# A change to a kernel

A Trainium2 kernel in Tile for eight cores. Each change is traced through the code before it is run; then its result is given, and at the end why.

## The inputs

From the reference program:

~~~python
D_MODEL = 1024
BATCH = 1
SEQ = 512
DEPTH = 2
GRID_W = 64
CTX_LEN = 256
N_MIXERS = 2
N_HEADS = 16
HEAD_DIM = D_MODEL // N_HEADS
NA_KH = 8
NA_KW = 16
SWA_KV_HEADS = 4
SWA_GROUP = N_HEADS // SWA_KV_HEADS
SWA_WINDOW = 128
SWA_BLOCK = 128
D_FF = 4 * D_MODEL
ROPE_BASE = 10000.0
NORM_EPS = 1e-6
NEG_INF = -1e30
N_NA_LAYERS = (DEPTH + 1) // 2
N_SWA_LAYERS = DEPTH // 2
kernel_name = "hybrid_natten_swa_prefix_dit"
_drawn_inputs = setup_float32
def setup_float32(seed: int = 0) -> dict:
    key = jax.random.key(0)
    ks = jax.random.split(key, 24)
    f = jnp.float32
    d = D_MODEL
    kv_w = SWA_KV_HEADS * HEAD_DIM
    def nrm(k, shape, scale):
        return jax.random.normal(k, shape, f) * scale
    return {
        "x": nrm(ks[0], (BATCH, SEQ, d), 1.0),
        "c": nrm(ks[1], (BATCH, d), 1.0),
        "ctx": nrm(ks[2], (BATCH, CTX_LEN, d), 1.0),
        "c_ctx": nrm(ks[3], (d,), 1.0),
        "ada_w": nrm(ks[4], (DEPTH, d, 6 * d), 0.5 * d ** -0.5),
        "ada_b": nrm(ks[5], (DEPTH, 6 * d), 0.02),
        "g_mix": 1.0 + nrm(ks[6], (DEPTH, d), 0.02),
        "g_mlp": 1.0 + nrm(ks[7], (DEPTH, d), 0.02),
        "mlp_w1": nrm(ks[8], (DEPTH, d, D_FF), d ** -0.5),
        "mlp_w2": nrm(ks[9], (DEPTH, D_FF, d), D_FF ** -0.5),
        "na_wqkv": nrm(ks[10], (N_NA_LAYERS, d, 3 * d), d ** -0.5),
        "na_q_gain": 1.0 + nrm(ks[11], (N_NA_LAYERS, HEAD_DIM), 0.02),
        "na_k_gain": 1.0 + nrm(ks[12], (N_NA_LAYERS, HEAD_DIM), 0.02),
        "na_rpb": nrm(ks[13], (N_NA_LAYERS, N_HEADS, 2 * NA_KH - 1, 2 * NA_KW - 1), 0.1),
        "na_wo": nrm(ks[14], (N_NA_LAYERS, d, d), d ** -0.5),
        "swa_wqkv": nrm(ks[15], (N_SWA_LAYERS, d, d + 2 * kv_w), d ** -0.5),
        "swa_q_gain": 1.0 + nrm(ks[16], (N_SWA_LAYERS, HEAD_DIM), 0.02),
        "swa_k_gain": 1.0 + nrm(ks[17], (N_SWA_LAYERS, HEAD_DIM), 0.02),
        "swa_sink": nrm(ks[18], (N_SWA_LAYERS, N_HEADS), 0.5),
        "swa_wo": nrm(ks[19], (N_SWA_LAYERS, d, d), d ** -0.5),
    }
def setup_float32(seed=0):
    import zlib
    import numpy as np
    out = dict(_drawn_inputs(seed))
    spreads = {}
    factors = {'g_mix': 8.0,
     'g_mlp': 4.422,
     'na_q_gain': 8.0,
     'na_k_gain': 8.0,
     'na_rpb': 8.0,
     'swa_q_gain': 8.0,
     'swa_k_gain': 8.0,
     'swa_sink': 8.0}
    for name, (base, spread) in spreads.items():
        noise = np.random.default_rng([zlib.crc32(name.encode()), seed]).standard_normal(out[name].shape)
        drawn = base * np.exp(spread * noise) if base else spread * noise
        out[name] = __import__('jax').numpy.asarray(drawn.astype(out[name].dtype))
    for name, factor in factors.items():
        out[name] = (out[name] * factor).astype(out[name].dtype)
    return out
def setup_inputs():
    return {k: jnp.asarray(v).astype(jnp.bfloat16) for k, v in setup_float32(0).items()}
~~~

## The kernel

This version passes the check below.

~~~python
import numpy as np
import ml_dtypes
from concourse import mybir
import concourse.bass as bass
BF = mybir.dt.bfloat16
F32 = mybir.dt.float32
FR = mybir.dt.float32r
I32 = mybir.dt.int32
AF = mybir.ActivationFunctionType
ALU = mybir.AluOpType
AX = mybir.AxisListType
G8 = [list(range(8))]
ALL = ("core_a", "core_b", "hbm")
EPS = 1e-6
NEG = -1e30
MAGIC = 1597463007
def input_shard_spec():
    return {
        "c": (None, ALL),
        "c_ctx": (ALL,),
        "ada_w": (None, ALL, None),
        "na_rpb": (None, ALL, None, None),
        "na_wo": (None, None, ALL),
        "swa_wo": (None, None, ALL),
        "swa_sink": (None, ALL),
        "mlp_w1": (None, None, ALL),
        "mlp_w2": (None, ALL, None),
    }
def _consts():
    ident = np.eye(128, dtype=np.float32)
    rev = ident[::-1].copy()
    kc = np.arange(32)[None, :, None]
    p = np.arange(128)[::-1]
    ci = (p // 8)[:, None, None]
    m = np.zeros((128, 3, 32, 8), np.float32)
    for t, (c0, k0) in enumerate(((0, 0), (16, 8), (48, 32))):
        c = c0 + ci
        cs = np.clip(c - 8, 0, 48)
        kk = k0 + kc
        ok = (kk >= cs) & (kk < cs + 16)
        m[:, t] = np.broadcast_to(np.where(ok, 0.0, NEG), (128, 32, 8))
    q = np.arange(128)[:, None]
    k = np.arange(128)[None, :]
    lo = np.where(k >= q, 0.0, NEG)
    up = np.where(k <= q, 0.0, NEG)
    big = np.concatenate([ident, rev, lo, up, m.reshape(128, -1)], 1)
    t = np.arange(512)
    t = (t % 8) * 64 + t // 8
    row, col = (t // 64).astype(np.float32), (t % 64).astype(np.float32)
    inv = 10000.0 ** (-np.arange(16, dtype=np.float32) / 16)
    ang = np.stack([row[:, None] * inv, col[:, None] * inv], 1).astype(np.float32)
    cos, sin = np.cos(ang), np.sin(ang)
    c2 = np.stack([cos, cos], 2).reshape(4, 128, 64)
    s2 = np.stack([-sin, sin], 2).reshape(4, 128, 64)
    rope = np.stack([c2, s2], 0).transpose(2, 0, 1, 3).reshape(128, 512)
    return big.astype(ml_dtypes.bfloat16), rope.astype(np.float32)
def kernel(tc, ins, outs):
    nc = tc.nc
    V, S, P, T = nc.vector, nc.scalar, nc.gpsimd, nc.tensor
    out = outs[0]
    pid = nc.sync.partition_id()
    big_np, rope_np = _consts()
    big_d = nc.inline_tensor(big_np, name="kbig")
    rope_d = nc.inline_tensor(rope_np, name="krope")
    from contextlib import ExitStack
    with ExitStack() as es:
        ET = mybir.EngineType
        es.enter_context(tc.manual_schedule(engines={ET.PE, ET.Activation, ET.DVE}))
        pool = es.enter_context(tc.sbuf_pool(name="sb", bufs=1))
        work = es.enter_context(tc.sbuf_pool(name="wk", bufs=2))
        psp = es.enter_context(tc.psum_pool(name="ps", bufs=4))
        pss = es.enter_context(tc.psum_pool(name="pS", bufs=2))
        cnt = [0]
        def sb(shape, dt, name=None):
            cnt[0] += 1
            return pool.tile(shape, dt, name=name or f"t{cnt[0]}")
        def wk(shape, dt, tag, bufs=2):
            cnt[0] += 1
            return work.tile(shape, dt, name=f"w{cnt[0]}", tag=tag, bufs=bufs)
        def tg(shape, dt, tag):
            cnt[0] += 1
            return pool.tile(shape, dt, name=f"g{cnt[0]}", tag=tag)
        def ps(shape, dt=F32):
            cnt[0] += 1
            return psp.tile(shape, dt, name=f"p{cnt[0]}", tag="ps")
        def psS(dt=F32):
            cnt[0] += 1
            return pss.tile([128, 1024], dt, name=f"s{cnt[0]}", tag="S")
        narrow = [False]
        def aux():
            return ps([128, 512]) if narrow[0] else psS()
        def after(inst, dep):
            tc.add_manual_dep(inst.ins, dep.ins.name, mybir.DependencyInfo(
                mybir.DependencyClass.Sync, mybir.DependencyReason.DATA), reason="load order")
        def bcast(dst, src, pat, stream, kind="repeat"):
            with tc.collective(replica_groups=G8, shared_outs=[dst], sems=1, stream=stream) as cc:
                (recv,) = cc.sems
                inc = cc.remote_dma_broadcast_einops(dst, src, remote_sem=recv, **{kind: pat})
                return cc.wait_inc(recv, inc, acquire=[dst])
        AGP = "R p f -> S p R f"
        A2AP = "R p S f -> S p R f"
        ada_b, g_mix, g_mlp = ins["ada_b"], ins["g_mix"], ins["g_mlp"]
        ppid = nc.gpsimd.partition_id()
        big = sb([128, 512 + 768], BF, "big")
        idb, rev = big[:, 0:128], big[:, 128:256]
        mlo, mup = big[:, 256:384], big[:, 384:512]
        vc = sb([2, 128], BF, "vc")
        vecA = sb([24, 128], BF, "vecA")
        vec = sb([18, 128], BF, "vec")
        adaw0 = tg([128, 6144], BF, "adaw")
        wq0 = sb([128, 8, 384], BF, "wq0")
        xt = {c: tg([128, 2, 1024], BF, "re" + c) for c in "CAB"}
        nc.sync.dma_start(out=vc[0:1, :], in_=ins["c"][:, :])
        nc.scalar.dma_start(out=vc[1:2, :], in_=ins["c_ctx"][:].rearrange("(a f) -> a f", a=1))
        nc.sync.dma_start(out=adaw0[:, 0:2048], in_=ins["ada_w"][0, :, 0:2048])
        nc.scalar.dma_start(out=big[:, 0:256], in_=big_d[:, 0:256])
        nc.scalar.dma_start(out=vecA[0:16, :], in_=ada_b[0, 0:2048].rearrange("(a f) -> a f", f=128))
        nc.scalar.dma_start(out=vecA[16:24, :], in_=g_mix[0, :].rearrange("(a f) -> a f", f=128))
        P.dma_start(out=vec[0:12, :], in_=ada_b[:, :].rearrange("i (j s f) -> s (i j) f", s=8, f=128)[bass.ds(ppid, 1)].rearrange("o r f -> (o r) f"))
        P.dma_start(out=vec[12:14, :], in_=g_mix[:, :].rearrange("i (s f) -> s i f", s=8)[bass.ds(ppid, 1)].rearrange("o r f -> (o r) f"))
        P.dma_start(out=vec[14:16, :], in_=g_mlp[:, :].rearrange("i (s f) -> s i f", s=8)[bass.ds(ppid, 1)].rearrange("o r f -> (o r) f"))
        for row, nm in ((16, "na_q_gain"), (17, "na_k_gain")):
            for hh in range(2):
                P.dma_start(out=vec[row:row + 1, hh * 64:hh * 64 + 64], in_=ins[nm][:, :])
        nc.sync.dma_start(out=xt["C"][:], in_=ins["ctx"][0].rearrange("(j p) f -> p j f", p=128))
        def wq_load(m):
            return nc.sync.dma_start(out=wq0[:, :, m * 128:m * 128 + 128],
                                     in_=ins["na_wqkv"][0].rearrange("(k p) f -> p k f", p=128)[:, :, bass.ds(pid * 128 + m * 1024, 128)])
        wq_load(0)
        wq_load(1)
        onesc = sb([128, 1], BF, "onesc")
        V.memset(onesc[:], 1.0)
        onesr = sb([1, 128], BF, "onesr")
        V.memset(onesr[:], 1.0)
        idr = sb([128, 128], FR, "idr")
        V.tensor_copy(idr[:], idb)
        epst = sb([128, 1], F32, "epst")
        V.memset(epst[:], EPS)
        vps = ps([128, 2], BF)
        T.transpose(vps[:], vc[:], idb[0:2, 0:2])
        sil = sb([128, 2], F32, "sil")
        S.activation(sil[:], vps[:], AF.Silu)
        S.preload_act_table_set("natural_log_exp_and_others")
        s4 = sb([128, 4], BF, "s4")
        V.tensor_copy(s4[:, 0:2], sil[:])
        V.tensor_tensor(s4[:, 2:4], sil[:], s4[:, 0:2], ALU.subtract)
        pm = ps([128, 16, 4])
        for i in range(16):
            T.matmul(pm[:, i, :], adaw0[:, i * 128:i * 128 + 128], s4[:], start=True, stop=True)
        part0 = sb([128, 16, 2], F32, "part0")
        p0 = V.tensor_reduce(part0[:], pm[:].rearrange("p i (e v) -> p i v e", e=2), AX.X, ALU.add)
        part0G = sb([128, 8, 32], F32, "part0G")
        p0g = bcast(part0G[:], part0[:].rearrange("p i v -> p (i v)"), AGP, "m")
        after(wq_load(2), p0)
        for i, c in enumerate("AB"):
            xv = ins["x"][0].rearrange("(r c) f -> c r f", c=64)
            for j in range(2):
                c0 = i * 32 + j * 16
                nc.sync.dma_start(out=xt[c][:, j, :], in_=xv[c0:c0 + 16])
        X = sb([128, 2, 272], BF, "X")
        P.memset(X[:], 0.0)
        for c in range(16):
            src = bass.AP(ins["na_rpb"], 0, [[31, 8], [465, 2], [1, 248]])
            nc.sync.dma_start(out=X[c * 8:c * 8 + 8, :, 16 - c:264 - c], in_=src)
        nc.sync.dma_start(out=big[:, 256:], in_=big_d[:, 256:])
        sinkr = sb([1, 2], BF, "sinkr")
        nc.sync.dma_start(out=sinkr[:], in_=ins["swa_sink"][:, :])
        gb = sb([128, 2, 64], BF, "gb")
        nc.sync.dma_start(out=gb[:, 0, :], in_=ins["swa_q_gain"][0, :].partition_broadcast(128))
        nc.sync.dma_start(out=gb[:, 1, :], in_=ins["swa_k_gain"][0, :].partition_broadcast(128))
        rope = sb([128, 2, 4, 64], F32, "rope")
        nc.sync.dma_start(out=rope[:].rearrange("p a b c -> p (a b c)"), in_=rope_d[:, :])
        chain = [p0g, p0g]
        def chained(inst, depth=2):
            after(inst, chain[-depth])
            chain.append(inst)
        chained(nc.sync.dma_start(out=adaw0[:, 2048:4096], in_=ins["ada_w"][0, :, 2048:4096]))
        chained(nc.sync.dma_start(out=adaw0[:, 4096:6144], in_=ins["ada_w"][0, :, 4096:6144]))
        wo, w1, w2 = {}, {}, {}
        def load_layer(i):
            depth = 2 - i
            wo[i] = sb([128, 8, 128], BF)
            w1[i] = sb([128, 8, 512], BF) if i == 0 else tg([128, 8, 512], BF, "whi0")
            w2[i] = sb([128, 4, 1024], BF) if i == 0 else tg([128, 4, 1024], BF, "whi1")
            chained(nc.sync.dma_start(out=wo[i][:], in_=ins["na_wo" if i == 0 else "swa_wo"][0].rearrange("(k p) f -> p k f", p=128)), depth)
            w1v = ins["mlp_w1"][i].rearrange("(k p) f -> p k f", p=128)
            w2v = ins["mlp_w2"][i].rearrange("(k p) f -> p k f", p=128)
            for q in range(2):
                chained(nc.sync.dma_start(out=w1[i][:, q * 4:q * 4 + 4, :], in_=w1v[:, q * 4:q * 4 + 4, :]), depth)
            for q in range(2):
                chained(nc.sync.dma_start(out=w2[i][:, q * 2:q * 2 + 2, :], in_=w2v[:, q * 2:q * 2 + 2, :]), depth)
        load_layer(0)
        uG = {"C": tg([128, 8, 256], BF, "ugC"), "L": tg([128, 8, 512], BF, "ugL")}
        ms0 = {"C": sb([128, 2], F32), "L": sb([128, 4], F32)}
        def x_in(c, key, t0, g, ev):
            pt = psS(BF)
            for e in range(2):
                for j in range(2):
                    T.transpose(pt[:, e * 256 + j * 128:e * 256 + j * 128 + 128], xt[c][:, j, (g * 2 + e) * 128:(g * 2 + e) * 128 + 128], idb)
            dst = uG[key][:, g * 2:g * 2 + 2, t0 * 128:t0 * 128 + 256]
            src = pt[:, 0:512].rearrange("p (e t) -> p e t", e=2)
            if ev is V:
                V.tensor_copy(dst, src)
            else:
                S.copy(dst, src)
        def x_sq(c, key, t0):
            for j in range(2):
                sq = wk([128, 1024], BF, "sq", 1)
                S.activation(sq[:], xt[c][:, j, :], AF.Square, accum_out=ms0[key][:, t0 + j:t0 + j + 1])
        SQ = {}
        def ssq_send(c):
            pq = aux()[:, 0:2]
            for j in range(2):
                T.matmul(pq[:, j:j + 1], SQ[c][:, j * 128:j * 128 + 128], onesc[:], start=True, stop=True)
            def post():
                own_ = sb([128, 2], F32)
                V.tensor_copy(own_[:], pq)
                allq = sb([128, 8, 2], F32)
                bcast(allq[:], own_[:], AGP, "q" + c)
                QQ[c] = allq
            return post
        def stats_a(ms, nt, v):
            epsms = sb([128, nt], F32)
            V.tensor_scalar(epsms[:], ms[:], EPS / 1024, EPS * EPS, ALU.mult, ALU.add)
            ln = sb([128, nt], F32)
            S.activation(ln[:], ms[:], AF.Ln, bias=epst[:], scale=1.0 / 1024)
            st2 = sb([128, nt, 2], BF)
            P.memset(st2[:], 0.0)
            S.activation(st2[:, :, v], ln[:], AF.Exp, scale=0.5)
            rstd = sb([128, nt], F32)
            S.activation(rstd[:], ln[:], AF.Exp, scale=-0.5)
            r2 = sb([128, nt], FR)
            S.activation(r2[:], ln[:], AF.Exp, scale=-1.0)
            return dict(nt=nt, rstd=rstd, r2=r2, epsms=epsms, st2=st2)
        def stats_b(st, keep=0):
            nt = st["nt"]
            pr = aux()
            for j in range(nt):
                T.matmul(pr[0:2, j * 128:j * 128 + 128], st["st2"][:, j, :], idb, start=True, stop=True)
            for _ in range(keep):
                T.matmul(pr[:, 512:768], idb, big[:, 0:256], start=True, stop=True)
            rows = sb([2, nt * 128], BF)
            st["rows"] = rows
            return lambda: S.copy(rows[:], pr[0:2, 0:nt * 128])
        def st_a(c):
            ms = sb([128, 2], F32)
            V.tensor_reduce(ms[:], QQ[c][:].rearrange("p r j -> p j r"), AX.X, ALU.add)
            ST[c] = stats_a(ms, 2, VV[c])
        def st_b(c, keep=0):
            return stats_b(ST[c], keep)
        QQ, ST = {}, {}
        VV = {"C": 1, "A": 0, "B": 0}
        sx = {}
        for g in range(4):
            x_in("C", "C", 0, g, V)
        x_sq("C", "C", 0)
        vps = psS(BF)
        T.transpose(vps[:, 0:24], vecA[:], idb[0:24, 0:24])
        vA = sb([128, 24], F32, "vA")
        V.tensor_copy(vA[:], vps[:, 0:24])
        mod0 = sb([128, 2, 8, 2], F32, "mod0")
        V.tensor_reduce(mod0[:].rearrange("p j s v -> p (j s v)"), part0G[:].rearrange("p r f -> p f r"), AX.X, ALU.add)
        V.tensor_tensor(mod0[:], mod0[:], vA[:, 0:16].rearrange("p (j s) -> p j s", j=2).unsqueeze(3).to_broadcast([128, 2, 8, 2]), ALU.add)
        a0 = sb([128, 8, 2], F32, "a0")
        V.scalar_tensor_tensor(a0[:], mod0[:, 1], 1.0, vA[:, 16:24].unsqueeze(2).to_broadcast([128, 8, 2]), ALU.add, ALU.mult)
        sh0 = sb([128, 8, 2], BF, "sh0")
        V.tensor_copy(sh0[:], mod0[:, 0])
        def brow(shG, w, width):
            pb = aux()
            for k in range(8):
                T.matmul(pb[0:2, 0:width], shG[:, k, :], w[:, k, :], start=(k == 0), stop=(k == 7))
            r = sb([2, width], BF)
            return r, lambda: S.copy(r[:], pb[0:2, 0:width])
        def do(f):
            p = f()
            if p:
                p()
        whi, wlo = {}, {}
        def fold(v):
            whi[v] = tg([128, 8, 384], BF, f"whi{v}")
            wlo[v] = tg([128, 8, 256], BF, f"wlo{v}")
            for k in range(8):
                if v == 1 and k % 2 == 0:
                    S.activation(whi[v][:, k, :], wq0[:, k, :], AF.Copy, scale=a0[:, k, v:v + 1])
                else:
                    V.tensor_scalar(whi[v][:, k, :], wq0[:, k, :], a0[:, k, v:v + 1], None, ALU.mult)
        def fold_lo(v):
            for k in range(8):
                V.scalar_tensor_tensor(wlo[v][:, k, :], wq0[:, k, 0:256], a0[:, k, v:v + 1], whi[v][:, k, 0:256], ALU.mult, ALU.subtract)
        fold(1)
        fold_lo(1)
        fold(0)
        own = {}
        def own_mods(layer, adaw, js, stream):
            nm = len(js)
            pmS = aux()
            pm = pmS[:, 0:32 * nm].rearrange("p (s m v) -> p s m v", s=8, m=nm)
            for s in range(8):
                for mi, j in enumerate(js):
                    c0 = j * 1024 + s * 128
                    T.matmul(pm[:, s, mi, :], adaw[:, c0:c0 + 128], s4[:], start=True, stop=True)
            part = sb([128, 8, nm * 2], F32)
            V.tensor_reduce(part[:].rearrange("p s (m v) -> p s m v", v=2), pm.rearrange("p s m (e v) -> p s m v e", e=2), AX.X, ALU.add)
            rec = sb([128, 8, nm * 2], F32)
            bcast(rec[:], part[:], A2AP, stream, kind="rearrange")
            return rec
        def own_mods2(layer, rec, js):
            vT = vBT[:]
            nm = len(js)
            md = sb([128, nm, 2], F32)
            V.tensor_reduce(md[:].rearrange("p m v -> p (m v)"), rec[:].rearrange("p r f -> p f r"), AX.X, ALU.add)
            V.tensor_tensor(md[:], md[:], vT[:, layer * 6 + js[0]:layer * 6 + js[-1] + 1].unsqueeze(2).to_broadcast([128, nm, 2]), ALU.add)
            for mi, j in enumerate(js):
                own[layer, j] = md[:, mi, :]
        def amul(layer, j, grow):
            a = sb([128, 2], F32)
            V.tensor_scalar(a[:], own[layer, j], 1.0, vBT[:, grow - 24:grow - 23], ALU.add, ALU.mult)
            return a
        def gather_sh(lst, stream):
            n = len(lst)
            s_ = sb([128, n, 2], F32)
            for i, (l, j) in enumerate(lst):
                V.tensor_copy(s_[:, i, :], own[l, j])
            g = sb([128, 8, n * 2], F32)
            bcast(g[:], s_[:].rearrange("p n v -> p (n v)"), AGP, stream)
            return g
        def gather_sh2(g, n):
            res = []
            for i in range(n):
                b = sb([128, 8, 2], BF)
                V.tensor_copy(b[:], g[:, :, i * 2:i * 2 + 2])
                res.append(b)
            return res
        gqk = sb([128, 1], F32, "gqk")
        vBT = sb([128, 18], F32, "vBT")
        def vec_t():
            vps = psS(BF)
            T.transpose(vps[:, 0:18], vec[:], idb[0:18, 0:18])
            V.tensor_copy(vBT[:], vps[:, 0:18])
            V.scalar_tensor_tensor(gqk[:], vBT[:, 16:17], 0.125, vBT[:, 17:18], ALU.mult, ALU.mult)
        def warm(n):
            w = aux()
            for _ in range(n):
                T.matmul(w[:, 0:256], idb, big[:, 0:256], start=True, stop=True)
        QB = {}
        qT = {"C": sb([128, 256], FR, "qTC"), "L": tg([128, 512], FR, "qTL")}
        kT = {"C": tg([128, 256], FR, "kTC"), "L": tg([128, 512], FR, "kTL")}
        Vt = {("C", j): sb([128, 128], BF) for j in range(2)}
        Vt.update({("L", j): sb([128, 128], BF) for j in range(4)})
        Vs = [sb([128, 128], BF) for _ in range(3)]
        def qkv0_hi(c, v, tiles, zs, ks):
            for k in ks:
                for z, j in zip(zs, tiles):
                    T.matmul(z[:], uG[c][:, k, j * 128:j * 128 + 128], whi[v][:, k, :], start=(k == 0), stop=False)
        def qkv0_lo(c, v, tiles, zs, ks):
            for k in ks:
                for z, j in zip(zs, tiles):
                    T.matmul(z[:, 0:256], uG[c][:, k, j * 128:j * 128 + 128], wlo[v][:, k, :], start=False, stop=False)
        def qkv0_b(c, zs, tiles):
            st = sx[c]
            for i, j in enumerate(tiles):
                T.matmul(zs[i][:], st["rows"][:, j * 128:j * 128 + 128], b0[:], start=False, stop=True)
        def qkv0_fin(c, zs, tiles, late=False):
            st = sx[c]
            nt = len(tiles)
            ss = wk([128, nt, 4], F32, f"ss{nt}")
            ln = wk([128, nt, 4], F32, f"ln{nt}")
            rq = wk([128, nt * 4], F32, f"rq{nt}")
            for i, j in enumerate(tiles):
                sq = wk([128, 256], F32, "qsq")
                S.activation(sq[:], zs[i][:, 0:256], AF.Square)
                V.tensor_reduce(ss[:, i, :], sq[:].rearrange("p (h d) -> p h d", h=4), AX.X, ALU.add)
            for i, j in enumerate(tiles):
                S.activation(ln[:, i, :], ss[:, i, :], AF.Ln, bias=st["epsms"][:, j:j + 1], scale=1.0 / 64)
            S.activation(rq[:], ln[:].rearrange("p a b -> p (a b)"), AF.Exp, scale=-0.5)
            def post():
                qns = []
                for i, j in enumerate(tiles):
                    qn = wk([128, 256], FR, "qn", 4)
                    qns.append(qn)
                    V.tensor_tensor(qn[:].rearrange("p (h d) -> p h d", h=4), zs[i][:, 0:256].rearrange("p (h d) -> p h d", h=4),
                                    rq[:, i * 4:i * 4 + 4].unsqueeze(2).to_broadcast([128, 4, 64]), ALU.mult)
                for i, j in enumerate(tiles):
                    S.activation(Vt[c, j][:], zs[i][:, 256:384], AF.Copy, scale=st["rstd"][:, j:j + 1])
                QB["q"] = qns
                return qns
            return post if late else post()
        def qkv0_tr(c, qns, tiles):
            pt = aux()
            for i, qn in enumerate(qns):
                T.matmul(pt[:, i * 128:i * 128 + 128], qn[:, 0:128], idr[:], start=True, stop=True)
                T.matmul(pt[:, 256 + i * 128:384 + i * 128], qn[:, 128:256], idr[:], start=True, stop=True)
            tok = slice(tiles[0] * 128, tiles[0] * 128 + 256)
            def post():
                S.activation(qT[c][:, tok], pt[:, 0:256], AF.Copy, scale=gqk[:])
                V.tensor_copy(kT[c][:, tok], pt[:, 256:512])
            return post
        ucnt = [0]
        class Unit:
            def __init__(self, smm, n, vts, po, hh, post, o=0):
                self.o = o
                self.smm, self.n, self.vts, self.po, self.hh, self.post = smm, n, vts, po, hh, post
                self.i = ucnt[0]
                ucnt[0] += 1
            def s(self):
                self.sp = psS()
                self.smm(self.sp)
            def mx(self):
                self.nm = wk([128, 1], F32, "nm", 4)
                V.reduce_max(self.nm[:], self.sp[:, self.o:self.o + self.n], AX.X, negate=True)
                self.pr = wk([128, 641], BF, "pr", 3)
                self.l = wk([128, 1], F32, "l", 4)
                S.activation(self.pr[:, 0:self.n], self.sp[:, self.o:self.o + self.n], AF.Exp, bias=self.nm[:], accum_out=self.l[:])
            def norm(self):
                w = len(self.vts) * 128
                V.reciprocal(self.l[:], self.l[:])
                self.pn = wk([128, 640], BF, "pn", 3)
                V.tensor_scalar(self.pn[:, 0:w], self.pr[:, 0:w], self.l[:], None, ALU.mult)
            def tr(self):
                w = len(self.vts) * 128
                tp = ps([128, w], BF)
                for t in range(len(self.vts)):
                    T.transpose(tp[:, t * 128:t * 128 + 128], self.pn[:, t * 128:t * 128 + 128], idb)
                self.PT = wk([128, 640], BF, "PT", 4)
                if self.i % 4:
                    S.copy(self.PT[:, 0:w], tp[:])
                else:
                    V.tensor_copy(self.PT[:, 0:w], tp[:])
            def pv(self):
                hh = self.hh
                if hh == 0:
                    self.po.append(ps([128, 128]))
                po = self.po[0]
                for t, vt in enumerate(self.vts):
                    T.matmul(po[hh * 64:hh * 64 + 64, :], vt, self.PT[:, t * 128:t * 128 + 128], start=(t == 0), stop=(t == len(self.vts) - 1))
        def run_units(us, fills, lag):
            n = len(us)
            narrow[0] = True
            us[0].s()
            later = []
            for i in range(n + lag):
                if i + 1 < n:
                    us[i + 1].s()
                if i < n:
                    us[i].mx()
                j = i - lag
                if 0 <= j < n:
                    us[j].pv()
                if 0 <= i - 1 < n:
                    us[i - 1].norm()
                    us[i - 1].tr()
                if 0 <= j < n and us[j].post:
                    us[j].post(us[j].po[0])
                for p in later:
                    p()
                narrow[0] = i + 1 < n
                later = [p for p in [f() for f in fills.get(i, ())] if p]
            for p in later:
                p()
            narrow[0] = False
        oT = {c: sb([128, 256], BF, "oT" + c) for c in "CAB"}
        oG = {}
        def ag_o(c):
            oG[c] = tg([128, 8, 256], BF, "re" + c)
            bcast(oG[c][:], oT[c][:], AGP, c)
        def ev_o(c, b, last):
            def f(po):
                V.tensor_copy(oT[c][:, b * 128:b * 128 + 128], po[:])
                if last:
                    ag_o(c)
            return f
        def units_ctx():
            us = []
            for b in range(2):
                po = []
                for hh in range(2):
                    hs = slice(hh * 64, hh * 64 + 64)
                    def smm(sp, hs=hs, b=b):
                        T.matmul(sp[:, 0:256], qT["C"][hs, b * 128:b * 128 + 128], kT["C"][hs, :], start=True, stop=True)
                    us.append(Unit(smm, 256, [Vt["C", j][:, hs] for j in range(2)], po, hh, ev_o("C", b, b == 1) if hh else None))
            return us
        def units_lat():
            us = []
            for b in range(4):
                w0 = (0, 64, 192, 256)[b]
                vl = ((Vt["L", 0], Vt["L", 1]), (Vs[0], Vs[1]), (Vs[1], Vs[2]), (Vt["L", 2], Vt["L", 3]))[b]
                po = []
                for hh in range(2):
                    hs = slice(hh * 64, hh * 64 + 64)
                    def smm(sp, hs=hs, b=b, hh=hh, w0=w0):
                        q = qT["L"][hs, b * 128:b * 128 + 128]
                        T.matmul(sp[:, 0:256], rev, Bt[:, hh, (0, 1, 1, 2)[b], :], start=True, stop=False)
                        T.matmul(sp[:, 0:256], q, kT["L"][hs, w0:w0 + 256], start=False, stop=True)
                        T.matmul(sp[:, 256:512], q, kT["C"][hs, :], start=True, stop=True)
                    us.append(Unit(smm, 512, [t[:, hs] for t in (*vl, Vt["C", 0], Vt["C", 1])], po, hh,
                                   ev_o("AB"[b // 2], b % 2, b % 2 == 1) if hh else None))
            return us
        warm(10)
        zC = [ps([128, 384]) for _ in range(2)]
        qkv0_hi("C", 1, (0, 1), zC, range(8))
        for g in range(4):
            qkv0_lo("C", 1, (0, 1), zC, (2 * g, 2 * g + 1))
            x_in("A", "L", 0, g, S)
        sx["C"] = stats_a(ms0["C"], 2, 1)
        do(lambda: stats_b(sx["C"]))
        b0, cp = brow(sh0, wq0, 384)
        cp()
        fold_lo(0)
        zA = [ps([128, 384]) for _ in range(2)]
        for g in range(4):
            qkv0_hi("L", 0, (0, 1), zA, (2 * g, 2 * g + 1))
            if g == 0:
                qkv0_b("C", zC, (0, 1))
                x_sq("A", "L", 0)
            x_in("B", "L", 2, g, V)
        x_sq("B", "L", 2)
        qnC = qkv0_fin("C", zC, (0, 1))
        xTo = {"C": sb([128, 256], BF, "xTC"), "L": sb([128, 512], BF, "xTL")}
        P.dma_start(out=xTo["C"][:].unsqueeze(1), in_=uG["C"][:, bass.ds(ppid, 1), :])
        P.dma_start(out=xTo["L"][:].unsqueeze(1), in_=uG["L"][:, bass.ds(ppid, 1), :])
        qkv0_lo("L", 0, (0, 1), zA, range(8))
        sx["L"] = stats_a(ms0["L"], 4, 0)
        vec_t()
        zB = [ps([128, 384]) for _ in range(2)]
        HB = lambda ks: qkv0_hi("L", 0, (2, 3), zB, ks)
        LB = lambda ks: (lambda: qkv0_lo("L", 0, (2, 3), zB, ks))
        HB(range(0, 2))
        do(lambda: qkv0_tr("C", qnC, (0, 1)))
        HB(range(2, 4))
        do(lambda: stats_b(sx["L"]))
        HB(range(4, 6))
        qkv0_b("L", zA, (0, 1))
        HB(range(6, 8))
        qnA = qkv0_fin("L", zA, (0, 1))
        def fin_b():
            qkv0_b("L", zB, (2, 3))
            return qkv0_fin("L", zB, (2, 3), True)
        def tr_b():
            do(lambda: qkv0_tr("L", QB["q"], (2, 3)))
            for i, s_ in enumerate((64, 192, 320)):
                a, b = s_ // 128, s_ // 128 + 1
                P.tensor_copy(Vs[i][0:64, :], Vt["L", a][64:128, :])
                P.tensor_copy(Vs[i][64:128, :], Vt["L", b][0:64, :])
        def mods_0():
            QB["rec"] = own_mods(0, adaw0, [2, 3, 4, 5], "m")
        Bt = sb([128, 2, 3, 256], BF, "Bt")
        for hh in range(2):
            for t, base in ((0, 16), (1, 8), (2, 0)):
                xv = bass.AP(X[:].tensor, X[:, hh, base:base + 1].offset, [list(X[:].ap[0]), [1, 32], [31, 8]])
                P.tensor_tensor(Bt[:, hh, t, :].rearrange("p (k r) -> p k r", r=8), xv,
                                big[:, 512 + t * 256:768 + t * 256].rearrange("p (k r) -> p k r", r=8), ALU.add)
        a_mlp0, g0, sh_m0 = [None], [None], [None]
        def mods0_a():
            own_mods2(0, QB["rec"], [2, 3, 4, 5])
            a_mlp0[0] = amul(0, 4, 38)
            g0[0] = gather_sh([(0, 3)], "m")
        def mods0_b():
            sh_m0[0] = gather_sh2(g0[0], 1)[0]
        hin = {"C": xTo["C"][:], "A": xTo["L"][:, 0:256], "B": xTo["L"][:, 256:512]}
        H, HID, PART, REC, T2 = {}, {}, {}, {}, {}
        def put_u(c, u):
            g = tg([128, 8, 256], BF, "ug" + c)
            bcast(g[:], u[:], AGP, c)
            uG[c] = g
        def put_sq(c, hn):
            SQ[c] = wk([128, 256], BF, "sqs", 3)
            S.activation(SQ[c][:], hn, AF.Square)
        def send_u(c, hn, a, v):
            u = tg([128, 256], BF, "us" + c)
            S.activation(u[:], hn, AF.Copy, scale=a[:, v:v + 1])
            put_u(c, u)
            put_sq(c, hn)
        GA = {}
        def wo_u(c, layer, a):
            v = VV[c]
            if layer not in GA:
                GA[layer] = sb([128, 2], F32)
                V.tensor_tensor(GA[layer][:], own[layer, 2], a[:], ALU.mult)
            ha = wk([128, 256], F32, "ha")
            S.activation(ha[:], hin[c], AF.Copy, scale=a[:, v:v + 1])
            py = ps([128, 256])
            for r in range(8):
                T.matmul(py[:], wo[layer][:, r, :], oG[c][:, r, :], start=(r == 0), stop=(r == 7))
            def post():
                u = tg([128, 256], BF, "us" + c)
                V.scalar_tensor_tensor(u[:], py[:], GA[layer][:, v:v + 1], ha[:], ALU.mult, ALU.add)
                put_u(c, u)
                hn = sb([128, 256], F32)
                V.scalar_tensor_tensor(hn[:], py[:], own[layer, 2][:, v:v + 1], hin[c], ALU.mult, ALU.add)
                H[c] = hn
                put_sq(c, hn[:])
            return post
        PZ = {}
        def mlp1_k(c, layer, ms):
            for m in ms:
                if m % 2 == 0:
                    PZ[c] = ps([128, 512])
                pz = PZ[c, m] = PZ[c][:, m % 2 * 256:m % 2 * 256 + 256]
                ms_ = slice(m * 128, m * 128 + 128)
                for k in range(8):
                    T.matmul(pz, w1[layer][:, k, ms_], uG[c][:, k, :], start=(k == 0 and m % 2 == 0), stop=False)
        def mlp1_b(c, layer, brows, ms):
            if c not in HID or HID[c][1] != layer:
                HID[c] = (tg([128, 4, 256], BF, "hi" + c), layer)
            hid = HID[c][0]
            for m in ms:
                T.matmul(PZ[c, m], brows[:, m * 128:m * 128 + 128], ST[c]["rows"][:], start=False, stop=(m % 2 == 1))
            def post():
                for m in ms:
                    rl = wk([128, 256], F32, "rl", 3)
                    S.activation(rl[:], PZ[c, m], AF.Relu)
                    V.tensor_tensor(hid[:, m, :], rl[:], rl[:], ALU.mult)
            return post
        def mlp1(c, layer, brows, ms):
            mlp1_k(c, layer, ms)
            return mlp1_b(c, layer, brows, ms)
        def mlp2(c, layer, s2s):
            hid = HID[c][0]
            if 0 in s2s:
                PART[c] = tg([128, 8, 256], BF, "ug" + c)
            part = PART[c]
            for s2 in s2s:
                pz = ps([128, 512])
                for e in range(2):
                    s_ = s2 * 2 + e
                    for m in range(4):
                        T.matmul(pz[:, e * 256:e * 256 + 256], w2[layer][:, m, s_ * 128:s_ * 128 + 128], hid[:, m, :], start=(m == 0), stop=(m == 3))
                dst = part[:, s2 * 2:s2 * 2 + 2, :].rearrange("p s f -> p (s f)")
                if s2 % 2:
                    V.tensor_copy(dst, pz[:])
                else:
                    S.copy(dst, pz[:])
        def a2a(c, layer):
            rec = tg([128, 8, 256], BF, "re" + c)
            bcast(rec[:], PART[c][:], A2AP, c, kind="rearrange")
            REC[c] = rec
            pr2 = psS()
            for j in range(2):
                T.matmul(pr2[:, j * 128:j * 128 + 128], ST[c]["r2"][:, j:j + 1].to_broadcast([128, 128]), idr[:], start=True, stop=True)
            t2 = tg([128, 256], F32, "t2" + c)
            S.activation(t2[:], pr2[:, 0:256], AF.Copy, scale=own[layer, 5][:, VV[c]:VV[c] + 1])
            T2[c] = t2
        def red_mm(c, wide=False):
            py = psS()[:, 0:256] if wide else ps([128, 256])[:]
            for r in range(8):
                T.matmul(py, idb, REC[c][:, r, :], start=(r == 0), stop=(r == 7))
            return py
        def red(c):
            py = red_mm(c)
            tmp = wk([128, 256], F32, "rt", 3)
            V.tensor_tensor(tmp[:], py, T2[c][:], ALU.mult)
            return tmp
        bm = {}
        def bm0():
            bm[0], cp = brow(sh_m0[0], w1[0], 512)
            return cp
        mods_0()
        run_units(units_ctx() + units_lat(), {
            0: [LB(range(8)), lambda: do(lambda: qkv0_tr("L", qnA, (0, 1))), lambda: warm(12)],
            1: [fin_b, lambda: warm(5)],
            2: [lambda: warm(4)],
            3: [tr_b, lambda: warm(4)],
            4: [mods0_a, lambda: warm(4)],
            5: [lambda: warm(4)],
            6: [lambda: warm(4)],
            7: [mods0_b, lambda: wo_u("C", 0, a_mlp0[0])],
            8: [bm0],
            9: [lambda: ssq_send("C"), lambda: warm(4)],
            10: [lambda: mlp1_k("C", 0, (0,))],
            11: [lambda: st_a("C"), lambda: mlp1_k("C", 0, (1,))],
            12: [lambda: do(lambda: wo_u("A", 0, a_mlp0[0])), lambda: st_b("C")],
            13: [lambda: mlp1_b("C", 0, bm[0], (0, 1)), lambda: mlp1("C", 0, bm[0], (2, 3))],
        }, 2)
        a_mlp0 = a_mlp0[0]
        adaw1 = tg([128, 6144], BF, "adaw")
        wq1 = tg([128, 8, 256], BF, "wlo1")
        for q in range(3):
            chained(nc.sync.dma_start(out=adaw1[:, q * 2048:q * 2048 + 2048], in_=ins["ada_w"][1, :, q * 2048:q * 2048 + 2048]), 1)
        wv = ins["swa_wqkv"][0].rearrange("(k p) f -> p k f", p=128)
        chained(nc.sync.dma_start(out=wq1[:, :, 0:128], in_=wv[:, :, bass.ds(pid * 128, 128)]), 1)
        nc.sync.dma_start(out=wq1[:, :, 128:192], in_=wv[:, :, bass.ds((pid // 2) * 64 + 1024, 64)])
        nc.sync.dma_start(out=wq1[:, :, 192:256], in_=wv[:, :, bass.ds((pid // 2) * 64 + 1280, 64)])
        load_layer(1)
        do(lambda: wo_u("B", 0, a_mlp0))
        mlp2("C", 0, (0, 1))
        do(lambda: ssq_send("A"))
        mlp2("C", 0, (2, 3))
        a2a("C", 0)
        st_a("A")
        mlp1_k("A", 0, (0,))
        do(lambda: st_b("A"))
        mlp1_k("A", 0, (1,))
        do(lambda: mlp1_b("A", 0, bm[0], (0, 1)))
        do(lambda: ssq_send("B"))
        do(lambda: mlp1("A", 0, bm[0], (2, 3)))
        gbq = sb([128, 2, 64], F32, "gbq")
        P.tensor_scalar(gbq[:, 0, :], gb[:, 0, :], 0.125, None, ALU.mult)
        P.tensor_copy(gbq[:, 1, :], gb[:, 1, :])
        rA = sb([128, 4, 3, 64], F32, "rA")
        rB = sb([128, 4, 3, 64], F32, "rB")
        gsw = gbq[:].rearrange("p g (a s f) -> p g a s f", a=2, s=2)
        for j in range(4):
            for h_ in range(3):
                P.tensor_tensor(rA[:, j, h_], gbq[:, h_ // 2], rope[:, 0, j], ALU.mult)
                for s_ in range(2):
                    P.tensor_tensor(rB[:, j, h_].rearrange("p (a s f) -> p a s f", a=2, s=2)[:, :, s_, :],
                                    gsw[:, h_ // 2, :, 1 - s_, :],
                                    rope[:, 1, j].rearrange("p (a s f) -> p a s f", a=2, s=2)[:, :, s_, :], ALU.mult)
        h1 = sb([128, 512], F32, "h1")
        h1v = h1[:].rearrange("p (r c) -> p r c", r=8)
        HP = {}
        def h_pre(c):
            ha = wk([128, 256], F32, "ha")
            S.activation(ha[:], H[c][:], AF.Copy, scale=a_mix1[:, 0:1])
            t2a = wk([128, 256], F32, "t2a")
            S.activation(t2a[:], T2[c][:], AF.Copy, scale=a_mix1[:, 0:1])
            HP[c] = ha, t2a
        def h_next(c, ci):
            ha, t2a = HP[c]
            py = red_mm(c, c == "B")
            tu = wk([128, 256], F32, "rt", 3)
            V.tensor_tensor(tu[:], py, t2a[:], ALU.mult)
            u = tg([128, 256], BF, "us" + c)
            V.tensor_tensor(u[:], tu[:], ha[:], ALU.add)
            g = tg([128, 8, 256], BF, "ug" + c)
            bcast(g[:], u[:], AGP, c)
            uG[c] = g
            t_ = wk([128, 256], F32, "rt", 3)
            V.tensor_tensor(t_[:], py, T2[c][:], ALU.mult)
            hn = wk([128, 256], F32, "hn1")
            V.tensor_tensor(hn[:], t_[:], H[c][:], ALU.add)
            SQ[c] = wk([128, 256], BF, "sqs", 3)
            S.activation(SQ[c][:], hn[:], AF.Square)
            P.tensor_copy(h1v[:, :, ci * 32:ci * 32 + 32], hn[:].rearrange("p (c r) -> p r c", r=8))
        rec1 = own_mods(1, adaw1, [0, 1, 2, 3, 4, 5], "m")
        st_a("B")
        mlp2("A", 0, (0, 1))
        tC = red("C")
        hC = sb([128, 256], F32, "hC1")
        V.tensor_tensor(hC[:], tC[:], H["C"][:], ALU.add)
        mlp2("A", 0, (2, 3))
        a2a("A", 0)
        mlp1_k("B", 0, (0,))
        do(lambda: st_b("B"))
        mlp1_k("B", 0, (1,))
        do(lambda: mlp1_b("B", 0, bm[0], (0, 1)))
        own_mods2(1, rec1, [0, 1, 2, 3, 4, 5])
        a_mix1 = amul(1, 1, 37)
        a_mlp1 = amul(1, 4, 39)
        g1 = gather_sh([(1, 0), (1, 3)], "m")
        send_u("C", hC[:], a_mix1, 1)
        do(lambda: mlp1("B", 0, bm[0], (2, 3)))
        do(lambda: ssq_send("C"))
        h_pre("A")
        h_next("A", 0)
        mlp2("B", 0, (0, 1))
        st_a("C")
        do(lambda: ssq_send("A"))
        mlp2("B", 0, (2, 3))
        a2a("B", 0)
        sh_q1, sh_m1 = gather_sh2(g1, 2)
        q1T = tg([128, 512], FR, "qTL")
        k1T = tg([128, 512], FR, "kTL")
        v1T = sb([64, 512], BF, "v1T")
        kcT = tg([128, 256], FR, "kTC")
        V1 = sb([128, 4, 64], BF, "V1")
        Vc = [sb([128, 64], BF) for _ in range(2)]
        ZC, FC = [], {}
        def qkv1c_k():
            for j in range(2):
                z = ps([128, 128])
                ZC.append(z)
                tok = slice(j * 128, j * 128 + 128)
                for k in range(8):
                    T.matmul(z[:], uG["C"][:, k, tok], wq1[:, k, 128:256], start=(k == 0), stop=False)
        def qkv1c_b():
            for j in range(2):
                T.matmul(ZC[j][:], ST["C"]["rows"][:, j * 128:j * 128 + 128], b_q1[:, 128:256], start=False, stop=True)
        def qkv1c_fin():
            stC = ST["C"]
            ssc = wk([128, 2], F32, "ssc")
            rq = wk([128, 2], F32, "rqc")
            for j in range(2):
                sq = wk([128, 64], F32, "csq")
                S.activation(sq[:], ZC[j][:, 0:64], AF.Square, accum_out=ssc[:, j:j + 1])
            for j in range(2):
                S.activation(ssc[:, j:j + 1], ssc[:, j:j + 1], AF.Ln, bias=stC["epsms"][:, j:j + 1], scale=1.0 / 64)
            S.activation(rq[:], ssc[:], AF.Exp, scale=-0.5)
            for j in range(2):
                S.activation(Vc[j][:], ZC[j][:, 64:128], AF.Copy, scale=stC["rstd"][:, j:j + 1])
            FC["rq"] = rq
        def qkv1c_fin2():
            rq = FC["rq"]
            kns = []
            for j in range(2):
                kn = wk([128, 2, 64], FR, "kn")
                V.scalar_tensor_tensor(kn[:], ZC[j][:, 0:64].unsqueeze(1).to_broadcast([128, 2, 64]), rq[:, j:j + 1],
                                       gbq[:, 1, :].unsqueeze(1).to_broadcast([128, 2, 64]), ALU.mult, ALU.mult)
                kns.append(kn)
            FC["kn"] = kns
        def qkv1c_tr():
            pt = psS()
            for j in range(2):
                T.matmul(pt[:, j * 128:j * 128 + 128], FC["kn"][j][:].rearrange("p a d -> p (a d)"), idr[:], start=True, stop=True)
            return lambda: V.tensor_copy(kcT[:], pt[:, 0:256])
        ZS, FQ = {}, {}
        def qkv1_mm(c, js=(0, 1)):
            ZS.setdefault(c, [])
            for j in js:
                z = ps([128, 256])
                ZS[c].append(z)
                tok = slice(j * 128, j * 128 + 128)
                for k in range(8):
                    T.matmul(z[:], uG[c][:, k, tok], wq1[:, k, :], start=(k == 0), stop=False)
        def qkv1_rot(c, ci):
            st, zs = ST[c], ZS[c]
            ss = wk([128, 2, 3], F32, "ss1")
            ln = wk([128, 2, 3], F32, "ln1")
            rq = wk([128, 6], F32, "rq1")
            sw = lambda ap, s_: ap.rearrange("p (ha s f) -> p ha s f", s=2, f=16)[:, :, s_, :]
            t1s = []
            for j in range(2):
                T.matmul(zs[j][:], st["rows"][:, j * 128:j * 128 + 128], b_q1[:], start=False, stop=True)
            def squares(j):
                for h_ in range(3):
                    sq = wk([128, 64], F32, "qsq1", 3)
                    S.activation(sq[:], zs[j][:, h_ * 64:h_ * 64 + 64], AF.Square, accum_out=ss[:, j, h_:h_ + 1])
            def rotate(j):
                t1 = wk([128, 192], F32, "rt1", 4)
                t2 = wk([128, 192], F32, "rt2", 4)
                jj = ci * 2 + j
                V.tensor_tensor(t1[:], zs[j][:, 0:192], rA[:, jj].rearrange("p h d -> p (h d)"), ALU.mult)
                for s_ in range(2):
                    V.tensor_tensor(sw(t2[:], s_), sw(zs[j][:, 0:192], 1 - s_), sw(rB[:, jj].rearrange("p h d -> p (h d)"), s_), ALU.mult)
                V.tensor_tensor(t1[:], t1[:], t2[:], ALU.add)
                t1s.append(t1)
            squares(1)
            rotate(0)
            squares(0)
            rotate(1)
            for j in (1, 0):
                S.activation(ln[:, j, :], ss[:, j, :], AF.Ln, bias=st["epsms"][:, j:j + 1], scale=1.0 / 64)
            S.activation(rq[:], ln[:].rearrange("p a b -> p (a b)"), AF.Exp, scale=-0.5)
            FQ[c] = (t1s, rq)
        def qkv1_norm(c):
            st, zs = ST[c], ZS[c]
            t1s, rq = FQ[c]
            qks = [wk([128, 4, 64], FR, "qk1", 4) for _ in range(2)]
            t3 = lambda j: t1s[j][:].rearrange("p (h d) -> p h d", h=3)
            V.tensor_tensor(qks[0][:, 0:2], t3(0)[:, 0:2], rq[:, 0:2].unsqueeze(2).to_broadcast([128, 2, 64]), ALU.mult)
            for h_ in range(2):
                S.activation(qks[1][:, h_], t3(1)[:, h_], AF.Copy, scale=rq[:, 3 + h_:4 + h_])
            V.tensor_scalar(qks[0][:, 2:4], t3(0)[:, 2:3].to_broadcast([128, 2, 64]), rq[:, 2:3], None, ALU.mult)
            V.tensor_scalar(qks[1][:, 2:4], t3(1)[:, 2:3].to_broadcast([128, 2, 64]), rq[:, 5:6], None, ALU.mult)
            FQ[c] = qks
        def qkv1_v(c):
            st, zs = ST[c], ZS[c]
            vvs = []
            for j in range(2):
                vv = wk([128, 64], BF, "vv", 4)
                S.activation(vv[:], zs[j][:, 192:256], AF.Copy, scale=st["rstd"][:, j:j + 1])
                vvs.append(vv)
            FQ[c] = (FQ[c], vvs)
        def qkv1_tr(c, ci, pt, pv_):
            qks, vvs = FQ[c]
            for j in range(2):
                qkf = qks[j][:].rearrange("p a d -> p (a d)")
                T.matmul(pt[:, j * 128:j * 128 + 128], qkf[:, 0:128], idr[:], start=True, stop=True)
                T.matmul(pt[:, 256 + j * 128:256 + j * 128 + 128], qkf[:, 128:256], idr[:], start=True, stop=True)
                T.transpose(pv_[0:64, j * 128:j * 128 + 128], vvs[j][:], idb)
            nat = lambda ap: ap.rearrange("p (r c) -> p r c", r=8)[:, :, ci * 32:ci * 32 + 32]
            src = lambda ap: ap.rearrange("p (c r) -> p r c", r=8)
            def post():
                S.copy(nat(q1T[:]), src(pt[:, 0:256]))
                V.tensor_copy(nat(k1T[:]), src(pt[:, 256:512]))
                S.copy(nat(v1T[:]), src(pv_[0:64, 0:256]))
            return post
        qkv1c_k()
        b_q1, cp = brow(sh_q1, wq1, 256)
        cp()
        do(lambda: st_b("C"))
        qkv1_mm("A")
        qkv1c_b()
        h_pre("B")
        st_a("A")
        qkv1c_fin()
        h_next("B", 1)
        do(lambda: st_b("A", 12))
        qkv1c_fin2()
        do(lambda: ssq_send("B"))
        do(qkv1c_tr)
        qkv1_rot("A", 0)
        warm(6)
        st_a("B")
        qkv1_mm("B")
        qkv1_norm("A")
        do(lambda: st_b("B"))
        qkv1_v("A")
        qkv1_rot("B", 1)
        do(lambda: qkv1_tr("A", 0, ps([128, 512]), ps([128, 256], BF)))
        qkv1_norm("B")
        qkv1_v("B")
        warm(18)
        do(lambda: qkv1_tr("B", 1, psS(), ps([128, 256], BF)))
        warm(5)
        def v_nat():
            pt = ps([128, 4, 64], BF)
            for t in range(4):
                T.transpose(pt[:, t, :], v1T[:, t * 128:t * 128 + 128], idb[0:64, 0:64])
            return lambda: V.tensor_copy(V1[:], pt[:])
        hin = {"A": h1[:, 0:256], "B": h1[:, 256:512]}
        oT = {"A": sb([128, 256], BF, "o1A"), "B": sb([128, 256], BF, "o1B")}
        def units1(js):
            us = []
            for j in js:
                lo, hi = max(0, j - 1), min(3, j + 1)
                w = (hi - lo + 1) * 128
                po = []
                for hh in range(2):
                    hs = slice(hh * 64, hh * 64 + 64)
                    def smm(sp, hs=hs, j=j, hh=hh, lo=lo, hi=hi, w=w):
                        q = q1T[hs, j * 128:j * 128 + 128]
                        o = 512 - w
                        T.matmul(sp[:, o:512], q, k1T[hs, lo * 128:hi * 128 + 128], start=True, stop=False)
                        if j > 0:
                            T.matmul(sp[:, o:o + 128], idb, mlo, start=False, stop=(j == 3))
                        if j < 3:
                            T.matmul(sp[:, 384:512], idb, mup, start=False, stop=True)
                        T.matmul(sp[:, 512:768], q, kcT[hs, :], start=True, stop=True)
                        T.matmul(sp[:, 768:769], onesr[:], sinkr[:, hh:hh + 1], start=True, stop=True)
                    vts = [V1[:, t, :] for t in range(lo, hi + 1)] + [Vc[0][:], Vc[1][:]]
                    us.append(Unit(smm, w + 257, vts, po, hh, ev_o("AB"[j // 2], j % 2, j % 2 == 1) if hh else None, 512 - w))
            return us
        def bm1():
            bm[1], cp = brow(sh_m1, w1[1], 512)
            return cp
        run_units(units1((0, 1, 2, 3)), {
            0: [v_nat, lambda: warm(8)],
            1: [lambda: warm(4)],
            2: [lambda: warm(2)],
            3: [lambda: warm(1)],
            4: [lambda: warm(1)],
            5: [lambda: warm(1)],
            6: [lambda: warm(1)],
            7: [lambda: do(lambda: wo_u("A", 1, a_mlp1))],
            8: [lambda: do(lambda: ssq_send("A")), bm1],
        }, 2)
        b_m1 = bm[1]
        mlp1_k("A", 1, (0, 1, 2))
        st_a("A")
        do(lambda: st_b("A"))
        do(lambda: wo_u("B", 1, a_mlp1))
        mlp1_k("A", 1, (3,))
        do(lambda: mlp1_b("A", 1, b_m1, (0, 1)))
        do(lambda: mlp1_b("A", 1, b_m1, (2, 3)))
        do(lambda: ssq_send("B"))
        mlp2("A", 1, (0, 1))
        st_a("B")
        mlp2("A", 1, (2, 3))
        a2a("A", 1)
        mlp1_k("B", 1, (0,))
        do(lambda: st_b("B"))
        mlp1_k("B", 1, (1,))
        do(lambda: mlp1_b("B", 1, b_m1, (0, 1)))
        do(lambda: mlp1("B", 1, b_m1, (2, 3)))
        def final(c, ci):
            t_ = red(c)
            hf = sb([128, 256], BF)
            V.tensor_tensor(hf[:], t_[:], H[c][:], ALU.add)
            pt = ps([128, 256], BF)
            for j in range(2):
                T.transpose(pt[:, j * 128:j * 128 + 128], hf[:, j * 128:j * 128 + 128], idb)
            fin = sb([128, 2, 128], BF)
            V.tensor_copy(fin[:].rearrange("p j f -> p (j f)"), pt[:])
            fg = tg([128, 2, 8, 128], BF, ("wlo0", "ugC")[ci])
            bcast(fg[:], fin[:], "R p j f -> S p j R f", c)
            nc.sync.dma_start(out=out[0, ci * 256:ci * 256 + 256, :].rearrange("(j p) f -> p j f", p=128),
                              in_=fg[:].rearrange("p j r f -> p j (r f)"))
        mlp2("B", 1, (0, 1))
        final("A", 0)
        mlp2("B", 1, (2, 3))
        a2a("B", 1)
        final("B", 1)
~~~

## The check

Each version is built for the chip and then run in the instruction-level simulator with its race detector on. The run must end, and the outputs must be finite and agree with the reference within bounds. A version can fail by a data race, a semaphore race, a deadlock, NaN or inf, wrong values, a read of memory that it has not written, or a refusal by the build. The simulator fills memory that was never written with NaN and refuses most reads of bytes that still belong to an earlier tile. Tile gives a tile its slot at its first write; tiles of one tag take their slots in the order in which the code first writes them, while other ready work may be reordered; a deadlock over slots is found when the kernel is built. The race detector takes semaphore waits and drains, with what follows from them, as order. Queue order serves between TensorE's matmuls and transposes, except in the row-tile case below; on another engine it does not order a compute instruction's write after an earlier compute instruction's read, whatever the distance. It also counts as data races, when nothing orders them, two engines on one PSUM bank and 32-partition quadrant, reads included; two matmuls from different row tiles of one tiling mode into one bank and quadrant; and two Pool instructions in which different Q7 cores both read or both write the same 16 partitions, the cores being counted from each operand's start partition. A wait on an engine's compute instruction covers its earlier compute instructions. Most reads of SBUF or PSUM bytes last written under another tensor's name are refused, padding included.

## Change 1, to the kernel above

~~~diff
--- before.py
+++ after.py
@@ -87,6 +87,7 @@
             cnt[0] += 1
             return pss.tile([128, 1024], dt, name=f"s{cnt[0]}", tag="S")
         narrow = [False]
+        held = [None]
         def aux():
             return ps([128, 512]) if narrow[0] else psS()
         def after(inst, dep):
@@ -339,7 +340,7 @@
             V.tensor_copy(vBT[:], vps[:, 0:18])
             V.scalar_tensor_tensor(gqk[:], vBT[:, 16:17], 0.125, vBT[:, 17:18], ALU.mult, ALU.mult)
         def warm(n):
-            w = aux()
+            w = held[0] or aux()
             for _ in range(n):
                 T.matmul(w[:, 0:256], idb, big[:, 0:256], start=True, stop=True)
         QB = {}
@@ -433,12 +434,14 @@
                 po = self.po[0]
                 for t, vt in enumerate(self.vts):
                     T.matmul(po[hh * 64:hh * 64 + 64, :], vt, self.PT[:, t * 128:t * 128 + 128], start=(t == 0), stop=(t == len(self.vts) - 1))
-        def run_units(us, fills, lag):
+        def run_units(us, fills, lag, hold):
             n = len(us)
             narrow[0] = True
             us[0].s()
             later = []
             for i in range(n + lag):
+                if i == hold:
+                    held[0] = ps([128, 256])
                 if i + 1 < n:
                     us[i + 1].s()
                 if i < n:
@@ -458,6 +461,7 @@
             for p in later:
                 p()
             narrow[0] = False
+            held[0] = None
         oT = {c: sb([128, 256], BF, "oT" + c) for c in "CAB"}
         oG = {}
         def ag_o(c):
@@ -670,7 +674,7 @@
             11: [lambda: st_a("C"), lambda: mlp1_k("C", 0, (1,))],
             12: [lambda: do(lambda: wo_u("A", 0, a_mlp0[0])), lambda: st_b("C")],
             13: [lambda: mlp1_b("C", 0, bm[0], (0, 1)), lambda: mlp1("C", 0, bm[0], (2, 3))],
-        }, 2)
+        }, 2, 2)
         a_mlp0 = a_mlp0[0]
         adaw1 = tg([128, 6144], BF, "adaw")
         wq1 = tg([128, 8, 256], BF, "wlo1")
@@ -944,7 +948,7 @@
             6: [lambda: warm(1)],
             7: [lambda: do(lambda: wo_u("A", 1, a_mlp1))],
             8: [lambda: do(lambda: ssq_send("A")), bm1],
-        }, 2)
+        }, 2, 0)
         b_m1 = bm[1]
         mlp1_k("A", 1, (0, 1, 2))
         st_a("A")
~~~

### Trace

1. Hunks in order.
   - `held = [None]` adds a Python cell.
   - `w = held[0] or aux()` lets `warm` write a kept tile.
   - `run_units(us, fills, lag, hold)` takes `held[0] = ps([128, 256])` at trip `hold`: tag "ps", 1 KiB of one 2 KiB bank, 4 slots.
   - `held[0] = None` is set at the end.
   - The calls pass hold 2 (12 units, trips 0..13) and hold 0 (8 units, trips 0..9).
   - The "S" tag (2 slots of two banks) and all semaphores set by hand stay untouched.

2. Names and operands. Both calls of `run_units` carry the fourth argument, and `held` is defined before `warm`. `w[:, 0:256]` fits [128, 256], and the matmul writes 256 fp32 in one bank. Warm calls before, between and after the runs find None and use `aux()` as before. No instruction reads `w`, so unwritten bytes cannot be met.

3. The tile lives from its first warm to its last warm. In run one that is trip 2 to trip 9; in run two, trip 0 to trip 6. Meanwhile three "ps" slots remain. Question: does any first write need a slot whose release comes later in the code? PE, Activation and DVE follow program order, so that would be a deadlock at build if the release also waits, by data or by that order, for the write or for work behind it.

4. Does the pool hand out slots as a strict ring, so that the fourth tile after `held` must take its bank? In the printed code `zB`'s two tiles stay live from before run one until trip 2, while `qkv0_tr`'s `pt`, warm's tile, then unit 0's `tp` are first written. Under a ring, `tp` of trip 1 would need `zB[0]`'s slot, released only by `post` in trip 2, behind `qkv0_b` later on PE. That order would already lock before this change, so any free slot serves, and the count of live tiles decides.

5. Run one, trip 2. `pv(0)` writes `po`, then `tr(1)` writes `tp`: with `zB` twice that is 4, and `held` has no slot because its first write is still ahead. `later` then runs `fin_b`'s post, which reads `zB` for the last time. Only after that does `warm(4)` write `held`, with `zB` and `tp` both releasable. The early `tile()` call costs nothing.

6. Trip 3: `pv(1)` reuses `po`; `tp`; unit 1's post reads `po`; `tr_b` writes `pt` through the narrow `aux()`. Held plus at most three others are live. Trips 4 to 6: held, `po`, `tp` make 3.

7. Trip 7: unit 5's post frees `po`; `wo_u("C", ...)` writes `py` and hands its post to trip 8. Trip 8: `pv(6)` opens a new `po`, then `tr(7)` writes `tp`. Live: held, `py`, `po`, `tp`, exactly 4. Unit 6's `tp` was evacuated by its own `PT` copy, issued earlier. Then `later` reads `py`, and `bm0` writes `pb`: held, `po`, `pb`.

8. Trip 9: `tr(8)` gives held, `pb`, `po`, `tp`, again 4; unit 7's post and `cp` follow. `ssq_send` writes `pq`: held and `pq` remain. `warm(4)` is held's last write. Trip 10: `pq`, `po`, `tp`, then `PZ` after `pq` is copied. Trips 11 to 13 have no warm, and `PZ`, `po`, `tp`, `py` peak as in the old code, so no fifth slot is demanded.

9. Run two. Trip 0: `v_nat`'s `pt` and held. Trip 1: `pt`, held, `tp`, then `pt` is copied. Trips 2 to 6: held, `po`, `tp`. Trip 7's `py` and trip 8's `pq` and `pb` come after the last warm. The peak is 3 while held lives.

10. Bank hazards. Held has its own bank; the Trainium skill's PSUM page says a first matmul clears bits over its whole bank × quadrants, so a neighbour's accumulation group still open in that bank would suffer, yet two live tiles never share one. Repeated warms are full-K matmuls on TensorE, ordered by its queue, with no second row tile. The previous occupant's reads gate held's first write through the tile release; the next occupant also starts with a TensorE write using `start=True` or a transpose, so stale bits do not leak into it.

11. Weighing: no data consumer changes, and no live count exceeds four. The riskiest place is `tr(7)` in trip 8 and `tr(8)` in trip 9, where all four slots are used; it closes because `self.PT` has already copied the previous `tp`. The forecast is a pass, the residual doubt being slot bookkeeping.

Verdict before the run: it passes the check (chance of passing: 89 in 100).

### Result

The version passed the check.

## Why change 1 passed

A near version deadlocked:

~~~text
concourse.bass_interp.DeadlockException: Deadlock detected!
Tile p146_708 (needed by I-709, InstMatmult from kernel.py::424) is waiting for a slot of tag 'ps' of pool 'ps' (bufs=4); all of that tag's slots are held by p105_517, p106_518, p121_616, p144_702.
If the tiles on a line above must be live at the same time, raise bufs= for their tag or give some of them another tag.
Core 0, ins I-710, InstMatmult from kernel.py::424 deadlocked waiting for instruction I-709, InstMatmult from kernel.py::424 to start in instruction I-710
Core 0, ins I-712, InstTensorCopy from kernel.py::427 deadlocked waiting for instruction I-709, InstMatmult from kernel.py::424 to complete in instruction I-712
[cut]
~~~

From that version to this one:

~~~diff
--- before.py
+++ after.py
@@ -341,5 +341,5 @@
             V.scalar_tensor_tensor(gqk[:], vBT[:, 16:17], 0.125, vBT[:, 17:18], ALU.mult, ALU.mult)
         def warm(n):
-            w = held[0] or psS()
+            w = held[0] or aux()
             for _ in range(n):
                 T.matmul(w[:, 0:256], idb, big[:, 0:256], start=True, stop=True)
@@ -435,11 +435,12 @@
                 for t, vt in enumerate(self.vts):
                     T.matmul(po[hh * 64:hh * 64 + 64, :], vt, self.PT[:, t * 128:t * 128 + 128], start=(t == 0), stop=(t == len(self.vts) - 1))
-        def run_units(us, fills, lag):
+        def run_units(us, fills, lag, hold):
             n = len(us)
             narrow[0] = True
-            held[0] = ps([128, 256])
             us[0].s()
             later = []
             for i in range(n + lag):
+                if i == hold:
+                    held[0] = ps([128, 256])
                 if i + 1 < n:
                     us[i + 1].s()
@@ -674,5 +675,5 @@
             12: [lambda: do(lambda: wo_u("A", 0, a_mlp0[0])), lambda: st_b("C")],
             13: [lambda: mlp1_b("C", 0, bm[0], (0, 1)), lambda: mlp1("C", 0, bm[0], (2, 3))],
-        }, 2)
+        }, 2, 2)
         a_mlp0 = a_mlp0[0]
         adaw1 = tg([128, 6144], BF, "adaw")
@@ -948,5 +949,5 @@
             7: [lambda: do(lambda: wo_u("A", 1, a_mlp1))],
             8: [lambda: do(lambda: ssq_send("A")), bm1],
-        }, 2)
+        }, 2, 0)
         b_m1 = bm[1]
         mlp1_k("A", 1, (0, 1, 2))
~~~

The easiest place to break was trip 2 of run one. There `us[j].pv()` first writes unit 0's `po`, and `us[i - 1].tr()` then first writes unit 1's `tp`, while both `zB` tiles wait for `fin_b`'s late post, which runs only afterwards in `later`. That already makes four live "ps" tiles, the whole of `bufs=4`.

The near version took `held[0] = ps([128, 256])` ahead of the loop, so `warm(12)` in trip 0 gave it a slot. Its message fits that trip: `p146_708` is the tile that the transposes in `tr` need, and `I-712`, the copy that waits on them, matches the `S.copy` branch of unit 1. Counting `cnt` through the printed code gives the four holders: the `zB` pair (`p105_517`, `p106_518`), `held` (`p121_616`) and unit 0's `po` (`p144_702`), with unit 1's `tp` as `p146_708`. The `Vt` copies in the post that frees `zB` run on Activation behind `I-712`, in a manually ordered stream, so no slot could return.

`if i == hold:` together with the first call's `}, 2, 2)` delays the tile to trip 2. Its first write is that trip's `warm(4)`, after the `zB` post and after `tp` was copied. Slot-at-first-write is the checker's stated rule; the order comes from the code, and the four-slot limit from code and message alike.

On a chip. No chip run of this version is shown, and a pass in the simulator leaves that open.

The trace in hindsight. The forecast was right. Step 5 decided it: `zB` twice, `po` and `tp` make four, and `held` is first written only afterwards. The recount agrees, as it does for the four tiles in trips 8 and 9 and the peak of three in run two.

Step 2 has one slip: "Warm calls before, between and after the runs find None". No `warm` call stands after run two, and the calls in trips 0 and 1 of run one also find None.

Step 4 inferred from printed code that slots are not a strict ring; the pass agrees with that. The result settles the doubt in step 11 about slot bookkeeping for this build. Step 11 ranks trips 8 and 9 riskiest, yet the near run died in trip 2, already counted in step 5.

To carry over. When a long-lived tile is added to a full tag under a manual schedule, count the live tiles of that tag from its first write to its last use, including tiles whose evacuation is deferred to a later post.
